# A change to a kernel

A Trainium2 kernel in raw Bass. Each change is traced through the code before it is run; then its result is given, and at the end why.

## The inputs

From the reference program:

~~~python
D_MODEL = 1024
BATCH = 1
SEQ = 256
DEPTH = 1
DEC_BATCH = 8
DEC_SEQ = 4
PAST_LEN = 2048
PAGE_SIZE = 128
D_MIX = D_MODEL
D_CONV = D_MIX // 2
D_POOL = D_MIX - D_CONV
CONV_HEADS = 8
CONV_W = 3
POOL_WINDOWS = (2, 4, 8, 16)
N_POOL_GROUPS = len(POOL_WINDOWS)
POOL_GROUP = D_POOL // N_POOL_GROUPS
POOL_BUF = max(POOL_WINDOWS) - 1
D_IN = 3 * D_CONV + D_POOL
N_EXPERTS = 32
TOP_K = 4
D_FF = D_MODEL
SWIGLU_LIMIT = 7.0
SWIGLU_ALPHA = 1.702
EPS = 1e-5
kernel_name = "hymba_conv_pool_moe_step"
_drawn_inputs = setup_inputs
def setup_inputs(seed: int = 0) -> dict:
    key = jax.random.key(seed)
    ks = jax.random.split(key, 20)
    f = jnp.float32
    n = lambda k, s, sc: jax.random.normal(k, s, f) * sc
    return {
        "x_prompt": n(ks[0], (BATCH, SEQ, D_MODEL), 1.0),
        "x_sample": n(ks[1], (DEC_BATCH, DEC_SEQ, D_MODEL), 1.0),
        "state_conv": n(ks[2], (DEPTH, DEC_BATCH, CONV_W - 1, D_CONV), 1.0),
        "state_pool": n(ks[3], (DEPTH, DEC_BATCH, POOL_BUF, D_POOL), 1.0),
        "norm_mix_g": 1.0 + n(ks[4], (DEPTH, D_MODEL), 0.01),
        "w_in": n(ks[5], (DEPTH, D_MODEL, D_IN), D_MODEL ** -0.5),
        "conv_w": n(ks[6], (DEPTH, CONV_W, D_CONV), CONV_W ** -0.5),
        "pool_w": n(ks[7], (DEPTH, N_POOL_GROUPS, POOL_GROUP, POOL_GROUP), POOL_GROUP ** -0.5),
        "pool_scale": 1.0 + n(ks[8], (DEPTH, D_POOL), 0.1),
        "w_out": n(ks[9], (DEPTH, D_MIX, D_MODEL), D_MIX ** -0.5),
        "norm_ffn_g": 1.0 + n(ks[10], (DEPTH, D_MODEL), 0.01),
        "router_w": n(ks[11], (DEPTH, D_MODEL, N_EXPERTS), D_MODEL ** -0.5),
        "router_b": n(ks[12], (DEPTH, N_EXPERTS), 0.01),
        "exp_w1": n(ks[13], (DEPTH, N_EXPERTS, D_MODEL, 2 * D_FF), D_MODEL ** -0.5),
        "exp_b1": n(ks[14], (DEPTH, N_EXPERTS, 2 * D_FF), 0.01),
        "exp_w2": n(ks[15], (DEPTH, N_EXPERTS, D_FF, D_MODEL), D_FF ** -0.5),
        "exp_b2": n(ks[16], (DEPTH, N_EXPERTS, D_MODEL), 0.01),
        "final_norm_g": 1.0 + n(ks[17], (D_MODEL,), 0.01),
    }
def setup_inputs(seed=0):
    import zlib
    import numpy as np
    out = dict(_drawn_inputs(seed))
    spreads = {}
    factors = {'router_b': 2.938, 'exp_b1': 8.0, 'exp_b2': 8.0, 'final_norm_g': 5.725}
    for name, (base, spread) in spreads.items():
        noise = np.random.default_rng([zlib.crc32(name.encode()), seed]).standard_normal(out[name].shape)
        drawn = base * np.exp(spread * noise) if base else spread * noise
        out[name] = __import__('jax').numpy.asarray(drawn.astype(out[name].dtype))
    for name, factor in factors.items():
        out[name] = (out[name] * factor).astype(out[name].dtype)
    return out
~~~

## The kernel

This version passes the check below. Parts that the changes do not touch are left out, as marked.

~~~python
from contextlib import ExitStack
import concourse.bass as bass
from concourse import mybir
F32 = mybir.dt.float32
F32R = mybir.dt.float32r
I32 = mybir.dt.int32
U32 = mybir.dt.uint32
ALU = mybir.AluOpType
ACT = mybir.ActivationFunctionType
AX = mybir.AxisListType
P = 128
BANK = 512
# ... lines 13 to 18 left out
SLOTS = 64
# ... lines 20 to 23 left out
        self.sem, self.base, self.n = sem, 0, 0
    def inc(self, instruction, by=1):
# ... lines 26 to 29 left out
def hybrid_moe_layer(nc, x_prompt, x_sample, state_conv, state_pool, norm_mix_g, w_in, conv_w,
# ... lines 31 to 33 left out
    _, NP, D = x_prompt.shape
    NB, NT, _ = x_sample.shape
    NS = NB * NT
# ... lines 37 to 39 left out
    E = router_w.shape[2]
    F = exp_w2.shape[2]
    KD = D // P
    KC = DC // P
    NTILE = (T + P - 1) // P
    rows = [min(P, T - P * t) for t in range(NTILE)]
# ... lines 46 to 55 left out
    CY = CL - CB
    ctx = ExitStack()
    with ctx:
        def sb(name, shape, dt=F32):
            return ctx.enter_context(nc.sbuf_tensor(name, shape, dt))
        def sem(name):
            return ctx.enter_context(nc.semaphore(name))
        ring = sb("ring", [P, UNITS, 2, CHUNK])
        ring_at = nc.sbuf_base - 4 * UNITS * 2 * CHUNK
# ... lines 65 to 70 stand in the diff
        bias_at = nc.sbuf_base - 4 * 3 * BANK
# ... lines 72 to 78 stand in the diff
        pick_table = sb("pick_table", [P, E + 2])
        pick_logits = sb("pick_logits", [P, E + 1])
        ident = sb("ident", [P, P])
        before = sb("before", [P, P])
        ones = sb("ones", [P, P])
        slot_id = sb("slot_id", [P, SLOTS])
        vecs = sb("vecs", [P, 5 * KD])
        router_g = sb("router_g", [P, KD, E])
        bias_e = sb("bias_e", [P, E])
# ... lines 88 to 92 left out
        rms = sb("rms", [P, 3, NTILE])
# ... lines 94 to 99 left out
        combine = sb("combine", [P, NTILE, E + 2])
        rank = sb("rank", [P, NTILE, E + 2])
# ... lines 102 to 105 left out
        psum = ctx.enter_context(nc.psum_tensor("psum", [P, 8, BANK], F32))
# ... lines 107 to 147 left out
        z_pool_parts = nc.alloc_sbuf_tensor_at("z_pool_parts", [P, NG, 2 * T], F32R, offset=ring_at + 4 * (back_half + KD * D + KC * CL))
        bias_parts = nc.alloc_sbuf_tensor_at("bias_parts", [P, 3, BANK], F32R, offset=bias_at)
        extra = flat_work[:, 6 * D:8 * D]
# ... lines 151 to 153 left out
        gain_rows = extra[0:KD // 2, 1536:1536 + 2 * P]
        cache_rows = extra[:, 1024:1024 + DC]
        bias_high = [nc.alloc_sbuf_tensor_at(f"bias_high{i}", [P, BANK], F32R, offset=work_at + 4 * own)
# ... lines 157 to 164 stand in the diff
        z_conv = flat_h[:, 0:KC * T].rearrange("p (k n) -> p k n", k=KC)
        z_conv_parts = nc.alloc_sbuf_tensor_at("z_conv_parts", [P, KC, 2 * T], F32R, offset=work_at + 4 * KC * T)
        HIGH, LOW = slice(0, T), slice(T, 2 * T)
        OUT_BLOCKS = [(k, n) for ks in (range(KC, KD), range(KC)) for n in range(YN) for k in ks]
        IN_BLOCKS = 4 * KD
        conv_rows = sum_a[0:NB * CB].rearrange("p k n -> p (k n)")[:, 0:DC]
        pool_rows = sum_b[0:NB * PB].rearrange("p k n -> p (k n)")[:, 0:DPL]
        last_at = 6 * D + 768
        last_v = last_at + KC * NB * CB
        last_s = last_v + NG * PB
        u_last = flat_work[:, last_at:last_v].rearrange("p (k n) -> p k n", k=KC)
        v_first = flat_work[:, last_v:last_s].rearrange("p (k n) -> p k n", k=NG)
        v_last = flat_work[:, last_s:last_s + NG * NS].rearrange("p (k n) -> p k n", k=NG)
# ... lines 178 to 184 stand in the diff
            return (m + KC) % KD
        FINAL_DVE = ((0, 0), (2, 1), (0, 1))
        FINAL_ACT = ((1, 0), (1, 1), (2, 0))
        LAST_BANKS = (6, 7, 2, 3, 4, 5)
# ... lines 189 to 195 stand in the diff
        FIRST_SQUARES, LAST_SQUARES = NTILE, 3 * NTILE
        G_MIX, CONV_W, SCALE, G_FFN = 0, KD, KD + 3 * KC, 2 * KD + 2 * KC
# ... lines 198 to 222 left out
        cache_stored = sem("cache_stored")
# ... lines 224 to 256 left out
        x_rest_copied = sem("x_rest_copied")
        cache_ready = sem("cache_ready")
        shifted_ready = sem("shifted_ready")
        exp_ready = sem("exp_ready")
        mask_ready = sem("mask_ready")
# ... lines 262 to 267 stand in the diff
        bias_high_ready = sem("bias_high_ready")
        bias_step = sem("bias_step")
        first_ready = sem("first_ready")
        first_read = sem("first_read")
# ... lines 272 to 274 left out
        gated_ready = sem("gated_ready")
        g_ready = sem("g_ready")
# ... lines 277 to 298 left out
        final_act = sem("final_act")
        final_dve = sem("final_dve")
# ... lines 301 to 306 stand in the diff
            return v[:, :, begin:end].rearrange("p k (b t) -> p k b t", b=NB)[:, :, :, pad:pad + NT]
        def samples(v):
            return v[:, :, NP:T].rearrange("p k (b t) -> p k b t", b=NB)
        def natural(v, a):
            return v.rearrange("p (a q j) -> p a q j", a=a, j=2)
        def permuted(v, a):
            return v.rearrange("p (a j q) -> p a q j", a=a, j=2)
        def reg(engine, value, top):
            return value if isinstance(value, int) else engine.snap(value, min_val=0, max_val=top)
# ... lines 316 to 326 left out
        def _(sp):
            nc.sync.dma_start(x_acc[0:NS, 2, :], x_sample.rearrange("b t d -> (b t) d")).then_inc(x_landed[2], 16)
            nc.sync.dma_start(x_acc[:, 0, :], x_prompt[0][0:P, :]).then_inc(x_landed[0], 16)
            nc.sync.dma_start(x_acc[:, 1, :], x_prompt[0][P:2 * P, :]).then_inc(x_landed[1], 16)
            for j, col in enumerate(IN_COLUMNS):
                w_in_cols = w_in[0][:, col * DC:(col + 1) * DC].rearrange("(k p) n -> p k n", p=P)
                if j == 0:
# ... lines 334 to 337 left out
                    for src, at_row in ((conv_w[0].rearrange("w (k c) -> (w k) c", c=P), CONV_W),
                                        (pool_scale[0].rearrange("(k c) -> k c", c=P), SCALE),
                                        (norm_ffn_g[0].rearrange("(k c) -> k c", c=P), G_FFN)):
                        nc.sync.dma_start(vec_rows[at_row:at_row + src.shape[0], :], src).then_inc(vecs_landed, 16)
# ... lines 342 to 347 left out
            for part in range(2):
                for c in range(W1N):
                    row = 2 * E * (c % 2) + E * part
                    nc.sync.dma_start(bias_rows[row:row + E, c // 2, :],
                                      exp_b1[0][:, c * BANK:(c + 1) * BANK]).then_inc(bias_landed, 16)
                for c in range(YN):
                    row = 2 * E * c + E * part
                    nc.sync.dma_start(bias_rows[row:row + E, 2, :],
                                      exp_b2[0][:, c * BANK:(c + 1) * BANK]).then_inc(bias_landed, 16)
# ... lines 357 to 430 left out
            def store_half(t, n):
                own = slice(n * BANK, (n + 1) * BANK)
                nc.sync.dma_start(y_prompt[0][t * P:(t + 1) * P, own], x_norm[:, t, own]).then_inc(stored, 16)
# ... lines 434 to 441 left out
            nc.sync.dma_start(y_sample.rearrange("b t d -> (b t) d"), x_norm[0:NS, 2, :]).then_inc(stored, 16)
# ... lines 443 to 445 left out
        def _(pe):
            mm = nc.tensor.matmul
# ... lines 448 to 465 left out
            for j in range(4):
# ... lines 467 to 474 left out
                for k in range(KD):
                    if j == 0 and k == 0:
                        pe.wait_ge(x_low_ready, 1)
                    elif j == 0:
# ... lines 479 to 484 left out
                        if k == 7:
# ... lines 486 to 500 left out
                            nc.tensor.transpose(psum[:, 2, 0:4 * KD], vec_rows[:], ident[0:4 * KD, 0:4 * KD]).then_inc(front_t, 1)
# ... lines 502 to 517 left out
                    if KD * j + k in LOW_ON_DVE:
                        pe.wait_ge(dve_low_ready, LOW_ON_DVE.index(KD * j + k) + 1)
# ... lines 520 to 592 left out
            def add_b1(h, b, banks=range(W1N)):
                pe.wait_ge(picked_b1, 2 * h + b + 1)
                for c in banks:
                    own = slice(2 * E * (c % 2), 2 * E * (c % 2 + 1))
                    mm(psum[:, c, :], pick_b1[own], bias_parts[own, c // 2, :], start=True, stop=False,
                       skip_group_check=True)
            def add_b2(h, b, y_bank=4):
                pe.wait_ge(picked_b2, 2 * h + b)
                for c in range(YN):
# ... lines 602 to 627 stand in the diff
                    for k in range(4):
                        at_col = (4 * c + k) * P
                        last = nc.tensor.transpose(psum[:, 6 + c, k * P:(k + 1) * P],
                                                   gathered_rows[:, at_col:at_col + P], ident[:])
                    last.then_inc(gt_ready, 1)
            def turn_back(h, b):
                pe.wait_ge(gated_ready, 2 * h + b + 1)
# ... lines 635 to 645 left out
            def turn_caches():
# ... lines 647 to 649 left out
                for i in range(KC):
                    own = slice(i * P, (i + 1) * P)
# ... lines 652 to 656 left out
            def first_product(h, b, i, j, first=False, late=False):
# ... lines 658 to 660 left out
                    pe.wait_ge(landed[slot], 96 * h + 32 * (at_unit // UNITS + 1))
                for c in range(W1N):
                    if late and c == W1N - 1:
# ... lines 664 to 670 stand in the diff
                    last.then_inc(used, 1)
            def second_product(h, b, at_unit, i, h8=None, thirds=False, y_bank=4, between=None):
                slot = at_unit % UNITS
# ... lines 674 to 696 left out
            def spread_tile(h, b, j):
# ... lines 698 to 707 left out
                mm(psum[0:rows[t], 6 + j % 2, :], z, y_low[:, c, :], start=False, stop=True).then_inc(spread, 1)
            def period(h, b, first=False, spreads=True, final=False):
                direct = first and isinstance(h, int)
                second = isinstance(h, int) and h + b == 1
                if not direct:
# ... lines 713 to 715 left out
                else:
                    add_b1(h, b, (2,))
# ... lines 718 to 726 stand in the diff
                        elif not first:
                            pe.wait_ge(h_t_read, 4 * h + 2 * b)
                        turn_back(h, b)
                    for j in range(2):
# ... lines 731 to 739 stand in the diff
                    if second and i == 1:
                        turn_caches()
# ... lines 742 to 753 left out
            def last_tile(h8, j, bank, start):
# ... lines 755 to 757 left out
                mm(psum[0:rows[t], bank, :], z, y_low[:, c, :], start=False, stop=True).then_inc(spread, 1)
# ... lines 759 to 781 left out
            def round_of(r):
                h0 = reg(nc.tensor, r * HALF, ROUNDS * HALF)
                if isinstance(r, int):
                    pe.wait_ge(bias_step, 6)
                    pe.wait_ge(x_half_copied, 2)
                    pe.wait_ge(x_norm_ready, 2)
                    add_b1(0, 0, range(2))
                    keep_awake(3, ident[:], bank=7)
                    pe.wait_ge(x_norm_ready, NTILE)
# ... lines 791 to 816 left out
        def _(act):
            A = nc.scalar.activation
# ... lines 819 to 825 left out
            def high_parts(first, end):
                for c in range(first, end):
# ... lines 828 to 846 left out
                    A(w_high[:, c % 3, :], block, ACT.Copy).then_inc(w_high_ready, 1)
            def high_x(first, end):
                for k in range(first, end):
                    act.wait_ge(x_t_ready, k + 1)
                    A(x_parts[:, 0, k, :], psum[:, k % 4, 0:T], ACT.Copy,
                      scale=vecs[:, G_MIX + k:G_MIX + k + 1]).then_inc(x_high_ready, 1)
# ... lines 853 to 874 left out
            for g in range(NG):
                A(z_pool_parts[:, g, HIGH], psum[:, 4 + g, 0:T], ACT.Copy,
                  scale=vecs[:, SCALE + g:SCALE + g + 1]).then_inc(z_pool_high_ready, 1)
            high_parts(IN_BLOCKS, IN_BLOCKS + 2)
            for i in range(3 + NB):
# ... lines 880 to 882 left out
                if i < 9:
                    part, q = divmod(i, 3)
                    if q == 0:
                        A(bias_high[part][:], bias_rows[:, part, :], ACT.Copy).then_inc(bias_high_ready, 1)
                    else:
                        if q == 1:
                            act.wait_ge(bias_high_ready, part + 1)
                        own = slice(2 * E * (q - 1), 2 * E * (q - 1) + E)
# ... lines 891 to 894 left out
            for m in range(KD):
# ... lines 896 to 898 left out
                A(x1_sq[:, m, :], x1_t[:, m, :], ACT.Square).then_inc(x1_sq_ready, 1)
            act.wait_ge(logit_parts_ready, 1)
            A(logit_parts, psum[:, 7, 0:T], ACT.Copy).then_inc(logit_parts_read, 1)
            def copy_half(t):
                act.wait_ge(x1_turned, t + 1)
                A(x_acc[0:rows[t], t, 0:BANK], psum[0:rows[t], TURNED_BANKS[0][t], :], ACT.Copy).then_inc(x_half_copied, 1)
            def norm_x(n, t):
                A(permuted(x_norm[0:rows[t], t, n * BANK:(n + 1) * BANK], 2),
                  natural(psum[0:rows[t], TURNED_BANKS[n][t], :], 2), ACT.Copy,
                  scale=rms[0:rows[t], 1, t:t + 1]).then_inc(x_norm_ready, 1)
# ... lines 909 to 912 left out
            norm_x(0, 0)
            act.wait_ge(shifted_ready, 1)
            A(shifted[:], shifted[:], ACT.Exp).then_inc(exp_ready, 1)
# ... lines 916 to 932 stand in the diff
                    act.wait_ge(g_ready, 4 * h + 2 * b + i - 1)
                    A(gathered_rows[:, c * BANK:(c + 1) * BANK], psum[:, 6 + c, :], ACT.Copy).then_inc(g_read, 1)
            def copy_gathered_t(h, b):
# ... lines 936 to 942 stand in the diff
                    act.wait_ge(h_t_ready, 4 * h + 2 * b + c - 1)
                    A(h_t[:, 4 * c:4 * c + 4], psum[:, 6 + c, :], ACT.Copy).then_inc(h_t_read, 1)
            def copy_caches():
                act.wait_ge(cache_ready, 1)
                for at_row, n in ((0, CB), (32, NB * CB), (64, PB), (96, NS)):
                    last = A(cache_rows[at_row:at_row + n], psum[at_row:at_row + n, CACHE_BANK, :], ACT.Copy)
                last.then_inc(cache_read, 1)
            def sigmoids(h, b):
                for c in range(2):
                    act.wait_ge(gate_ready, 4 * h + 2 * b + c + 1)
                    A(sig[:, c, :], gate_act[:, c, :], ACT.Sigmoid, scale=SWIGLU_ALPHA).then_inc(sig_ready, 1)
            def high_y(h, b, at_used, y_bank=4):
                for c in range(YN):
# ... lines 956 to 959 left out
                    A(y_high[:, c, :], psum[:, y_bank + c, :], ACT.Copy, scale=gate_of[:, 1 - b:2 - b]).then_inc(y_high_ready, 1)
            def period(h, b, first=False, final=False):
                if not first:
                    copy_hidden_t(h, b)
# ... lines 964 to 969 stand in the diff
                if not first:
                    act.wait_ge(back_read, 2 * h + b)
# ... lines 972 to 974 left out
                act.wait_ge(back_read, 2 * h8)
                high_y(h8, 0, 12 * h8, y_bank=0)
# ... lines 977 to 984 stand in the diff
                    copy_gathered_t(h0, 0)
                period(h0, 0, first=True)
# ... lines 987 to 1000 left out
            for j in LAST_ORDER:
                c, t = divmod(j, NTILE)
                own = (slice(0, rows[t]), t, slice(c * BANK, (c + 1) * BANK))
                if j in LAST_ADDS:
                    act.wait_ge(last_added, LAST_ADDS.index(j) + 1)
                    src = x_acc[own]
                else:
                    act.wait_ge(spread, 12 * h8 - 5 + j)
                    src = psum[0:NS, LAST_BANKS[j], :]
# ... lines 1010 to 1013 left out
            for i, (t, n) in enumerate(FINAL_ACT):
# ... lines 1015 to 1018 left out
                own = (slice(0, rows[t]), t, slice(n * BANK, (n + 1) * BANK))
                A(x_norm[own], x_norm[own], ACT.Copy, scale=rms[0:rows[t], 2, t:t + 1]).then_inc(final_act, 1)
            act.wait_ge(final_dve, len(FINAL_DVE))
            nc.scalar.dma_start(y_prompt[0][0:P, BANK:2 * BANK], x_norm[:, 0, BANK:2 * BANK]).then_inc(stored, 16)
        @block.vector
        def _(dve):
# ... lines 1025 to 1060 left out
            def low_x(k):
                dve.wait_ge(x_high_ready, k + 1)
                V.scalar_tensor_tensor(out=x_parts[:, 1, k, :], in0=psum[:, k % 4, 0:T],
                                       scalar=vecs[:, G_MIX + k:G_MIX + k + 1],
                                       in1=x_parts[:, 0, k, :].bitcast(F32), op0=ALU.mult,
                                       op1=ALU.subtract).then_inc(x_low_ready, 1)
            def raw_x(k):
                V.tensor_copy(x_raw[:, k, :], psum[:, k % 4, 0:T]).then_inc(x_raw_ready, 1)
            def low_part(c):
                dve.wait_ge(w_high_ready, c + 1)
                V.tensor_tensor(w_low[:, c // KD, c % KD, :], w_in_sb[:, c // KD, c % KD, :],
                                w_high[:, c % 3, :].bitcast(F32), ALU.subtract).then_inc(dve_low_ready, 1)
# ... lines 1073 to 1086 left out
            V.tensor_copy(u_pad[:, :, CS:CL].rearrange("p k (b t) -> p k b t", b=NB)[:, :, :, 0:CB],
                          psum[:, 0, 0:KC * NB * CB].rearrange("p (k b t) -> p k b t", k=KC, b=NB)).then_inc(front_t_read, 1)
            V.tensor_copy(v_pad[:, :, PS:PL].rearrange("p k (b t) -> p k b t", b=NB)[:, :, :, 0:PB],
                          psum[:, 1, :].rearrange("p (k n) -> p k n", k=NG)[:, :, 0:NB * PB]
                          .rearrange("p k (b t) -> p k b t", b=NB)).then_inc(front_t_read, 1)
# ... lines 1092 to 1097 left out
            then(V.tensor_copy(rms_b[:, NP:T], psum[:, 6, T:T + NS]))
            V.tensor_tensor(rms_sq, rms_b, rms_b, ALU.mult).then_inc(rms_b_ready, 1)
# ... lines 1100 to 1102 left out
            rms_s = rms_b[:, NP:T].rearrange("p (b t) -> p b t", b=NB).unsqueeze(1).to_broadcast([P, KC, NB, NT])
            V.tensor_tensor(v_pad[:, :, PB:PB + NP], psum[:, 4:8, 0:NP], over_heads(rms_b[:, 0:NP]), ALU.mult)
            V.tensor_tensor(tails(v_pad, PS, PL, PB), samples(psum[:, 4:8, :]), rms_s, ALU.mult).then_inc(proj_read, 1)
# ... lines 1106 to 1112 stand in the diff
            for g in range(NG):
                last = V.tensor_tensor(sums[g][:, g, PB:PB + 16], sums[g][:, g, PB:PB + 16], fix[:, g, :], ALU.mult)
            then(last)
            for g, w in enumerate(WINDOWS):
                last = V.scalar_tensor_tensor(out=p_t[:, g, PB:PL], in0=sums[g][:, g, PB:PL], scalar=1.0 / w,
                                              in1=v_pad[:, g, PB:PL], op0=ALU.mult, op1=ALU.subtract)
            last.then_inc(pooled, 1)
            dve.wait_ge(w_mix_used, 2 * KD)
            V.tensor_tensor(c_gate, psum[:, 0:4, 0:T], rms_sq.unsqueeze(1).to_broadcast([P, KC, T]),
                            ALU.mult).then_inc(proj_read, 1)
            dve.wait_ge(proj_read, 2)
            V.tensor_copy(v_first, v_pad[:, :, NP:NP + PB])
            V.tensor_copy(v_last.rearrange("p k (b t) -> p k b t", b=NB), tails(v_pad, PS, PL, PB)).then_inc(last_ready, 1)
            dve.wait_ge(w_mix_used, 3 * KD)
            V.tensor_tensor(u_pad[:, :, CB:CB + NP], psum[:, 4:8, 0:NP], c_gate[:, :, 0:NP], ALU.mult)
            V.tensor_tensor(tails(u_pad, CS, CL, CB), samples(psum[:, 4:8, :]), samples(c_gate), ALU.mult).then_inc(proj_read, 1)
            dve.wait_ge(proj_read, 3)
            for w in range(3):
                for j in range(KC):
                    wcol = vecs[:, CONV_W + KC * w + j:CONV_W + KC * w + j + 1]
                    src = u_pad[:, j, w:w + CY]
# ... lines 1134 to 1141 left out
            for g in range(NG):
                dve.wait_ge(z_pool_high_ready, g + 1)
                V.scalar_tensor_tensor(out=z_pool_parts[:, g, LOW], in0=psum[:, 4 + g, 0:T],
                                       scalar=vecs[:, SCALE + g:SCALE + g + 1],
                                       in1=z_pool_parts[:, g, HIGH].bitcast(F32),
                                       op0=ALU.mult, op1=ALU.subtract).then_inc(z_pool_low_ready, 1)
            dve.wait_ge(w_mix_used, IN_BLOCKS)
            V.tensor_tensor(z_conv[:, :, 0:NP], psum[:, 0:4, 0:NP], conv_y[:, :, 0:NP], ALU.mult)
            V.tensor_tensor(samples(z_conv), samples(psum[:, 0:4, :]), tails(conv_y, CS, CL, 0), ALU.mult).then_inc(z_conv_made, 1)
# ... lines 1151 to 1153 left out
            V.tensor_tensor(z_conv_parts[:, :, LOW], z_conv, z_conv_parts[:, :, HIGH].bitcast(F32),
                            ALU.subtract).then_inc(z_conv_low_ready, 1)
            V.tensor_copy(u_first, u_pad[:, :, NP:NP + CB])
            V.tensor_copy(u_last.rearrange("p k (b t) -> p k b t", b=NB), tails(u_pad, CS, CL, CB)[:, :, :, NT - CB:NT]).then_inc(last_ready, 1)
# ... lines 1158 to 1162 left out
            for i in range(3):
                dve.wait_ge(bias_high_ready, i + 1)
                for q in (1, 3):
                    own = slice(E * q, E * (q + 1))
# ... lines 1167 to 1175 left out
            def own(table, pair):
                return table[:, :, bass.ds(pair * 2, 2)].unsqueeze(3).to_broadcast([P, NTILE, 2, SLOTS])
            def build_place(h, b, pair):
                if not (isinstance(h, int) and h + b == 0):
                    dve.wait_ge(gated_ready, 2 * h + b)
                ids = slot_id[:].unsqueeze(1).unsqueeze(1).to_broadcast([P, NTILE, 2, SLOTS])
                V.tensor_tensor(place[:], ids, own(rank, pair), ALU.is_equal).then_inc(place_ready, 1)
# ... lines 1183 to 1196 left out
            V.tensor_tensor(shifted[:], logits[:, :, 0:E], top8[:, :, 0:1].to_broadcast([P, NTILE, E]),
                            ALU.subtract).then_inc(shifted_ready, 1)
# ... lines 1199 to 1210 left out
            then(V.scalar_tensor_tensor(out=rank[:, :, 0:E],
                                        in0=psum[:, 3, 256:256 + NTILE * E].rearrange("p (t e) -> p t e", t=NTILE),
                                        scalar=1.0, in1=mask[:, 0:NTILE, :], op0=ALU.add, op1=ALU.mult))
# ... lines 1214 to 1218 left out
            V.tensor_tensor(combine[:, :, 0:E], combine[:, :, 0:E], denom[:].unsqueeze(2).to_broadcast([P, NTILE, E]),
                            ALU.mult).then_inc(combine_ready, 1)
# ... lines 1221 to 1227 stand in the diff
                V.tensor_tensor(x_acc[0:rows[t], t, c * BANK:(c + 1) * BANK],
                                x_acc[0:rows[t], t, c * BANK:(c + 1) * BANK],
# ... lines 1230 to 1234 left out
            def activate(h, b, at_used):
# ... lines 1236 to 1241 left out
                for c in range(2):
                    dve.wait_ge(sig_ready, 4 * h + 2 * b + c + 1)
                    V.tensor_tensor(sig[:, c, :], gate_act[:, c, :], sig[:, c, :], ALU.mult).then_inc(glu_ready, 1)
                for c in range(2):
                    dve.wait_ge(glu_ready, 4 * h + 2 * b + c + 1)
                    dve.wait_ge(lin_ready, 4 * h + 2 * b + c + 1)
                    V.scalar_tensor_tensor(out=gate_act[:, c, :].rearrange("p (j q) -> p q j", j=4),
                                           in0=psum[:, 2 + c, :].rearrange("p (q j) -> p q j", j=4), scalar=1.0,
                                           in1=sig[:, c, :].rearrange("p (q j) -> p q j", j=4),
                                           op0=ALU.add, op1=ALU.mult).then_inc(h_ready, 1)
            def low_y(h, b, y_bank=4):
                for c in range(YN):
                    dve.wait_ge(y_high_ready, 4 * h + 2 * b - 1 + c)
                    V.scalar_tensor_tensor(out=y_low[:, c, :], in0=psum[:, y_bank + c, :], scalar=gate_of[:, 1 - b:2 - b],
                                           in1=y_high[:, c, :].bitcast(F32), op0=ALU.mult,
                                           op1=ALU.subtract).then_inc(y_low_ready, 1)
            def period(h, b, pair, first=False, spreads=True, final=False):
# ... lines 1259 to 1261 left out
                        add_spread(h, b, j)
                if not final:
# ... lines 1264 to 1270 stand in the diff
                copy_back(h, b)
                if not final:
                    build_gated(h + b, 1 - b, pair + 1)
                if not first:
                    V.tensor_copy(pick_b2[:], picked(pair - 1)).then_inc(picked_b2, 1)
                activate(h, b, 12 * h + (8 if b else 4 if first else 2))
# ... lines 1277 to 1284 stand in the diff
                for j in range(YN * NTILE):
                    add_spread(h8, 0, j)
                low_y(h8, 0, y_bank=0)
                for j in LAST_ADDS if end else range(YN * NTILE):
# ... lines 1289 to 1293 left out
                    own = x_acc[0:rows[t], t, c * BANK:(c + 1) * BANK]
                    V.tensor_tensor(own, own, psum[0:rows[t], LAST_BANKS[j], :], ALU.add).then_inc(last_added, 1)
            def round_of(r):
                h0 = reg(nc.vector, r * HALF, ROUNDS * HALF)
                if not isinstance(r, int):
                    finish(h0)
                    V.tensor_copy(pick_b1[:], picked(0)).then_inc(picked_b1, 1)
                    V.tensor_scalar(slot_id[:], slot_id[:], float(SLOTS), None, ALU.add).then_inc(slot_step, 1)
# ... lines 1302 to 1304 left out
                if isinstance(r, int):
                    dve.wait_ge(most_read, 1)
                    then(V.tensor_scalar(more_f[:], most[:], float(SLOTS), None, ALU.is_gt))
                    for r_more in range(2, ROUNDS):
# ... lines 1309 to 1316 stand in the diff
                period(h0, 1, 1, spreads=False)
                with nc.vector.Fori(1, HALF - 1) as m:
# ... lines 1319 to 1330 left out
            dve.wait_ge(squares, FIRST_SQUARES + LAST_ORDER.index(2) + 1)
            V.tensor_tensor(x_norm[0:NS, 2, 0:BANK], psum[0:NS, LAST_BANKS[2], :], gain[0:NS, 0:BANK],
                            ALU.mult).then_inc(sample_gained, 1)
# ... lines 1334 to 1337 left out
            for t, n in FINAL_DVE:
                own = (slice(0, rows[t]), t, slice(n * BANK, (n + 1) * BANK))
                V.scalar_tensor_tensor(out=x_norm[own], in0=x_acc[own], scalar=rms[0:rows[t], 2, t:t + 1],
                                       in1=gain[own[0], own[2]], op0=ALU.mult, op1=ALU.mult).then_inc(final_dve, 1)
        @block.gpsimd
        def _(pool):
# ... lines 1344 to 1357 left out
            def first_rms():
# ... lines 1359 to 1361 left out
                G.tensor_tensor(rms[:, 0, :], rms[:, 0, :], half[:], ALU.pow).then_inc(rms_ready, 1)
            for c in range(4 * KD):
# ... lines 1364 to 1368 left out
                G.tensor_tensor(w_low[:, c // KD, c % KD, :], w_in_sb[:, c // KD, c % KD, :],
                                w_high[:, c % 3, :].bitcast(F32), ALU.subtract).then_inc(w_low_ready, 1)
            for c, (k, n) in enumerate(OUT_BLOCKS, IN_BLOCKS):
                cols = slice(n * BANK, (n + 1) * BANK)
                pool.wait_ge(w_high_ready, c + 1)
                G.tensor_tensor(w_out_low[:, k, cols], w_out_sb[:, k, cols], w_high[:, c % 3, :].bitcast(F32),
                                ALU.subtract).then_inc(w_low_ready, 1)
            pool.wait_ge(mean_ready, 1)
            G.tensor_tensor(rms[:, 1, :], rms[:, 1, :], half[:], ALU.pow).then_inc(rms_ready, 1)
            pool.wait_ge(cache_read, 1)
            nc.gpsimd.dma_start(new_conv_prompt[0, 0], cache_rows[0:CB]).then_inc(cache_stored, 16)
            nc.gpsimd.dma_start(new_conv_sample[0].rearrange("b j c -> (b j) c"),
                                cache_rows[32:32 + NB * CB]).then_inc(cache_stored, 16)
            nc.gpsimd.dma_start(new_pool_prompt[0, 0], cache_rows[64:64 + PB]).then_inc(cache_stored, 16)
            for b in range(NB):
                nc.gpsimd.dma_start(new_pool_sample[0, b, PB - NT:PB, :],
                                    cache_rows[96 + b * NT:96 + (b + 1) * NT]).then_inc(cache_stored, 16)
            pool.wait_ge(g_final_landed, 16)
            for t, n in GAINED:
                pool.wait_ge(last_added, LAST_ADDS.index(NTILE * n + t) + 1)
                own = (slice(0, rows[t]), t, slice(n * BANK, (n + 1) * BANK))
                G.tensor_tensor(x_norm[own], x_acc[own], gain[own[0], own[2]], ALU.mult).then_inc(gained, 1)
            pool.wait_ge(rms_ready, 3)
            G.tensor_tensor(rms[:, 2, :], rms[:, 2, :], half[:], ALU.pow).then_inc(rms_ready, 1)
# ... lines 1393 to 1412 left out
~~~

## The check

Each version is built for the chip and then run in the instruction-level simulator with its race detector on. The run must end, and the outputs must be finite and agree with the reference within bounds. A version can fail by a data race, a semaphore race, a deadlock, NaN or inf, wrong values, a read of memory that it has not written, or a refusal by the build. The simulator fills memory that was never written with NaN and refuses most reads of bytes that still belong to an earlier tile.

## Change 1, to the kernel above

~~~diff
--- before.py
+++ after.py
@@ -65,6 +65,7 @@
         back_half = 2 * 2 * CHUNK
         x_acc = sb("x_acc", [P, NTILE, D])
         x_norm = sb("x_norm", [P, NTILE, D])
+        x_norm_at = nc.sbuf_base - 4 * NTILE * D
         work = sb("work", [P, 8, D])
         work_at = nc.sbuf_base - 4 * 8 * D
         bias_rows = sb("bias_rows", [P, 3, BANK])
@@ -72,7 +73,7 @@
         gain = sb("gain", [P, D])
         back = sb("back", [P, 2, T], F32R)
         gate_of = sb("gate_of", [P, 2])
-        place = sb("place", [P, NTILE, 2, SLOTS])
+        place = sb("place", [P, NTILE, 2, SLOTS], F32R)
         gated = sb("gated", [P, NTILE, 2, SLOTS])
         pick_b1 = sb("pick_b1", [P, 2, SLOTS], F32R)
         pick_b2 = sb("pick_b2", [P, 2, SLOTS], F32R)
@@ -157,8 +158,11 @@
                      for i, own in enumerate((2 * 2 * KC * T - KC * T, 2 * 2 * KC * T - KC * T + BANK, 6 * D + 1536))]
         gate_act = work[:, 0, :].rearrange("p (b n) -> p b n", b=2)
         sig = work[:, 1, :].rearrange("p (b n) -> p b n", b=2)
-        gathered_rows = work[:, 2, :]
-        gathered_t = work[:, 3:5, :].rearrange("p s (k e n) -> p s k e n", k=KD, e=2)
+        x_high = nc.alloc_sbuf_tensor_at("x_high", [P, 2, D], F32R, offset=work_at + 4 * 2 * D)
+        x_high_samples = nc.alloc_sbuf_tensor_at("x_high_samples", [P, D], F32R, offset=work_at + 4 * D)
+        x_low = nc.alloc_sbuf_tensor_at("x_low", [P, NTILE, D], F32R, offset=x_norm_at)
+        gathered_t = work[:, 4, :].rearrange("p (k e n) -> p k e n", k=KD, e=2)
+        gathered_rows = work[:, 7, :]
         h_t = work[:, 5, :].rearrange("p (k e n) -> p k e n", k=KD, e=2)
         y_high = nc.alloc_sbuf_tensor_at("y_high", [P, YN, BANK], F32R, offset=work_at + 4 * 6 * D)
         y_low = nc.alloc_sbuf_tensor_at("y_low", [P, YN, BANK], F32R, offset=work_at + 4 * 7 * D)
@@ -178,7 +182,7 @@
         u_first = ramp[:, 0:KC * CB].rearrange("p (k n) -> p k n", k=KC)
         assert last_s + NG * NS <= 6 * D + 1024
         squared = (w2_flat[:, conv_at:conv_at + D], gain[:], w2_flat[:, conv_at:conv_at + D])
-        LOW_ON_DVE = (0, 14)
+        LOW_ON_DVE = (0,)
         IN_COLUMNS = (3, 1, 2, 0)
         IN_BANKS = (4, 0, 4, 0)
         def mix_bank(m):
@@ -189,7 +193,7 @@
         LAST_ADDS = (0, 1, 3, 4, 5)
         LAST_ORDER = (0, 2, 1, 3, 4, 5)
         GAINED = ((1, 0), (1, 1))
-        FIRST_BANKS = (7, 3, 6, 4, 5, 7, 4, 5)
+        FIRST_BANKS = (7, 3, 6, 4)
         CACHE_BANK = 5
         TURNED_BANKS = ((0, 1, 2), (4, 5, 6))
         REST_ORDER = (2, 0, 1)
@@ -262,6 +266,11 @@
         ranks_ready = sem("ranks_ready")
         combine_ready = sem("combine_ready")
         x_norm_ready = sem("x_norm_ready")
+        x_high_made = sem("x_high_made")
+        x_low_made = sem("x_low_made")
+        right_ready = sem("right_ready")
+        right_read = sem("right_read")
+        right_t_ready = sem("right_t_ready")
         most_read = sem("most_read")
         counts_ready = sem("counts_ready")
         g_final_landed = sem("g_final_landed")
@@ -301,6 +310,8 @@
         block = ctx.enter_context(nc.Block())
         def gather_order(h, b):
             return (0, 1) if isinstance(h, int) and h + b == 1 else (1, 0)
+        def high_of(t):
+            return x_high_samples[0:NS] if t == 2 else x_high[:, t, :]
         def lows_on_pool(c):
             return c + 1 - sum(own <= c for own in LOW_ON_DVE)
         def tails(v, begin, end, pad):
@@ -602,26 +613,42 @@
                     own = slice(2 * E * c, 2 * E * (c + 1))
                     mm(psum[:, y_bank + c, :], pick_b2[own], bias_parts[own, 2, :], start=True, stop=False,
                        skip_group_check=True)
+            def gather_half(c):
+                own = slice(c * BANK, (c + 1) * BANK)
+                for t in range(2):
+                    mm(psum[:, 6 + c, :], place[:, t], x_high[:, t, own], start=(t == 0), stop=False)
+                for t in range(2):
+                    mm(psum[:, 6 + c, :], place[:, t], x_low[:, t, own], start=False, stop=False)
+                return mm(psum[:, 6 + c, :], place[0:2 * NS, 2], x_low[0:2 * NS, 2, own], start=False, stop=True)
             def gather(h, b):
                 pe.wait_ge(place_ready, 2 * h + b + 1)
+                if isinstance(h, int) and h + b == 1:
+                    pe.wait_ge(x_low_made, 2 * NTILE)
                 for c in gather_order(h, b):
                     if c == 0:
                         pe.wait_ge(back_read, 2 * h + b)
-                    for t in range(NTILE):
-                        last = mm(psum[:, 6 + c, :], place[0:rows[t], t], x_norm[0:rows[t], t, c * BANK:(c + 1) * BANK],
-                                  start=(t == 0), stop=(t == NTILE - 1))
-                    last.then_inc(g_ready, 1)
+                    gather_half(c).then_inc(g_ready, 1)
             def gather_first(k):
                 if k >= 2:
                     turned = min(k - 1, NTILE)
                     pe.wait_ge(x_norm_ready, NTILE + turned)
                     pe.wait_ge(x_rest_copied, turned)
-                if FIRST_BANKS[k] in FIRST_BANKS[:k]:
-                    pe.wait_ge(first_read, FIRST_BANKS.index(FIRST_BANKS[k]) + 1)
                 for t in range(NTILE):
                     last = mm(psum[:, FIRST_BANKS[k], 0:P], x_norm[0:rows[t], t, k * P:(k + 1) * P],
-                              place[0:rows[t], t], start=(t == 0), stop=(t == NTILE - 1))
+                              place[0:rows[t], t].bitcast(F32), start=(t == 0), stop=(t == NTILE - 1))
                 last.then_inc(first_ready, 1)
+            def gather_right():
+                pe.wait_ge(x_rest_copied, NTILE)
+                pe.wait_ge(x_low_made, NTILE)
+                pe.wait_ge(x_high_made, NTILE + 1)
+                pe.wait_ge(first_read, 1)
+                gather_half(1).then_inc(right_ready, 1)
+            def turn_right():
+                pe.wait_ge(right_read, 1)
+                for k in range(4):
+                    last = nc.tensor.transpose(psum[:, 7, k * P:(k + 1) * P],
+                                               gathered_rows[:, BANK + k * P:BANK + (k + 1) * P], ident[:])
+                last.then_inc(right_t_ready, 1)
             def turn_gathered(h, b):
                 for c in range(2):
                     pe.wait_ge(g_read, 4 * h + 2 * b)
@@ -664,7 +691,7 @@
                         pe.wait_ge(first_read, 2)
                         add_b1(h, b, (c,))
                     for e in range(2):
-                        last = mm(psum[e * SLOTS:(e + 1) * SLOTS, c, :], gathered_t[:, b, 2 * i + j, e, :],
+                        last = mm(psum[e * SLOTS:(e + 1) * SLOTS, c, :], gathered_t[:, 2 * i + j, e, :],
                                   ring_w1[:, slot, e, j, c * BANK:(c + 1) * BANK],
                                   start=False, stop=(i == 3 and j == 1), skip_group_check=True)
                 if j == 1:
@@ -718,9 +745,9 @@
                 if not (first or second):
                     turn_hidden(h, b)
                 for i in range(4):
-                    if direct and i > 0:
-                        gather_first(2 * i)
-                        gather_first(2 * i + 1)
+                    if direct and i == 1:
+                        gather_first(2)
+                        gather_first(3)
                     if i == 2:
                         if spreads:
                             pe.wait_ge(spread_read, 12 * h + 6 * b - 6)
@@ -731,9 +758,13 @@
                         if direct:
                             pe.wait_ge(first_read, 2 * i + j + 1)
                         first_product(h, b, i, j, first, late=direct and i + j == 0)
+                        if direct and i == 1 and j == 0:
+                            gather_right()
                         if spreads and 2 * i + j < 3:
                             spread_tile(h, b, 4 * i + 2 * j)
                             spread_tile(h, b, 4 * i + 2 * j + 1)
+                    if direct and i == 1:
+                        turn_right()
                     if second and i == 0:
                         pe.wait_ge(gt_read, 2)
                         turn_hidden(h, b)
@@ -916,17 +947,23 @@
             norm_x(0, 1)
             norm_x(0, 2)
             copy_half(2)
-            def gain_gathered(b, k, src):
-                return A(gathered_t[:, b, k], src.rearrange("p (e n) -> p e n", e=2), ACT.Copy,
+            def gain_gathered(k, src):
+                return A(gathered_t[:, k], src.rearrange("p (e n) -> p e n", e=2), ACT.Copy,
                          scale=vecs[:, G_OWN + k:G_OWN + k + 1])
             def copy_first(k):
                 act.wait_ge(first_ready, k + 1)
-                gain_gathered(0, k, psum[:, FIRST_BANKS[k], 0:P]).then_inc(first_read, 1)
+                gain_gathered(k, psum[:, FIRST_BANKS[k], 0:P]).then_inc(first_read, 1)
             copy_first(0)
             copy_first(1)
             for i, t in enumerate(REST_ORDER):
                 act.wait_ge(x1_turned, NTILE + 1 + i)
-                norm_x(1, t)
+                A(permuted(high_of(t)[:, BANK:D], 2), natural(psum[0:rows[t], TURNED_BANKS[1][t], :], 2), ACT.Copy,
+                  scale=rms[0:rows[t], 1, t:t + 1]).then_inc(x_norm_ready, 1)
+            for t in REST_ORDER:
+                act.wait_ge(x_norm_ready, t + 1)
+                A(high_of(t)[:, 0:BANK], x_norm[0:rows[t], t, 0:BANK], ACT.Copy).then_inc(x_high_made, 1)
+            act.wait_ge(x_high_made, 1)
+            A(x_low[NS:2 * NS, 2, :], high_of(2).bitcast(F32), ACT.Copy).then_inc(x_high_made, 1)
             nc.scalar.dma_start(gain[:], final_norm_g[None, :].to_broadcast([P, D])).then_inc(g_final_landed, 16)
             def copy_gathered(h, b):
                 for i, c in enumerate(gather_order(h, b)):
@@ -936,7 +973,7 @@
                 for c in range(2):
                     act.wait_ge(gt_ready, 4 * h + 2 * b + c - 1)
                     for k in range(4):
-                        last = gain_gathered(b, 4 * c + k, psum[:, 6 + c, k * P:(k + 1) * P])
+                        last = gain_gathered(4 * c + k, psum[:, 6 + c, k * P:(k + 1) * P])
                     last.then_inc(gt_read, 1)
             def copy_hidden_t(h, b):
                 for c in range(2):
@@ -964,6 +1001,8 @@
                 if isinstance(h, int) and h + b == 1:
                     copy_caches()
                 sigmoids(h, b)
+                if isinstance(h, int) and h + b == 1:
+                    act.wait_ge(cache_stored, 16 * (3 + NB))
                 if not final:
                     copy_gathered(h + b, 1 - b)
                     copy_gathered_t(h + b, 1 - b)
@@ -977,8 +1016,13 @@
             def round_of(r):
                 h0 = reg(nc.scalar, r * HALF, ROUNDS * HALF)
                 if isinstance(r, int):
-                    for k in range(2, KD):
-                        copy_first(k)
+                    copy_first(2)
+                    copy_first(3)
+                    act.wait_ge(right_ready, 1)
+                    A(gathered_rows[:, BANK:D], psum[:, 7, :], ACT.Copy).then_inc(right_read, 1)
+                    act.wait_ge(right_t_ready, 1)
+                    for k in range(4):
+                        gain_gathered(4 + k, psum[:, 7, k * P:(k + 1) * P]).then_inc(first_read, 1)
                 else:
                     finish(h0)
                     copy_gathered(h0, 0)
@@ -1106,7 +1150,6 @@
             dve.wait_ge(proj_read, 1)
             then(V.tensor_tensor(sum_a[:, :, 1:PL], v_pad[:, :, 1:PL], v_pad[:, :, 0:PL - 1], ALU.add))
             then(V.tensor_tensor(sum_b[:, 1:4, 3:PL], sum_a[:, 1:4, 3:PL], sum_a[:, 1:4, 1:PL - 2], ALU.add))
-            low_part(LOW_ON_DVE[1])
             then(V.tensor_tensor(sum_a[:, 2:4, 7:PL], sum_b[:, 2:4, 7:PL], sum_b[:, 2:4, 3:PL - 4], ALU.add))
             then(V.tensor_tensor(sum_b[:, 3, 15:PL], sum_a[:, 3, 15:PL], sum_a[:, 3, 7:PL - 8], ALU.add))
             sums = (sum_a, sum_b, sum_a, sum_b)
@@ -1221,7 +1264,7 @@
             dve.wait_ge(combine_ready, 1)
             def build_gated(h, b, pair):
                 dve.wait_ge(place_ready, 2 * h + b + 1)
-                V.tensor_tensor(gated[:], place[:], own(combine, pair), ALU.mult).then_inc(gated_ready, 1)
+                V.tensor_tensor(gated[:], place[:].bitcast(F32), own(combine, pair), ALU.mult).then_inc(gated_ready, 1)
             def add_spread(h, b, j):
                 c, t = divmod(j, NTILE)
                 dve.wait_ge(spread, 12 * h + 6 * b - 11 + j)
@@ -1264,7 +1307,12 @@
                     dve.wait_ge(used, at_first)
                     V.tensor_copy(pick_b1[:], picked(pair + 1)).then_inc(picked_b1, 1)
                     if first and isinstance(h, int):
-                        dve.wait_ge(first_ready, KD)
+                        dve.wait_ge(first_ready, 4)
+                        for i, t in enumerate(REST_ORDER):
+                            dve.wait_ge(x_high_made, i + 1)
+                            V.tensor_tensor(x_low[0:rows[t], t, 0:BANK], x_norm[0:rows[t], t, 0:BANK],
+                                            high_of(t)[:, 0:BANK].bitcast(F32), ALU.subtract).then_inc(x_low_made, 1)
+                        dve.wait_ge(right_ready, 1)
                     else:
                         dve.wait_ge(g_ready, 4 * h + 2 * b)
                     build_place(h + b, 1 - b, pair + 1)
@@ -1277,8 +1325,6 @@
                 if final:
                     dve.wait_ge(used, 12 * h + 9)
                     V.tensor_copy(pick_b2[:], picked(PAIRS - 1)).then_inc(picked_b2, 1)
-                if isinstance(h, int) and h + b == 1:
-                    dve.wait_ge(cache_stored, 16 * (3 + NB))
                 if not first:
                     low_y(h, b)
             def finish(h8, end=False):
@@ -1309,8 +1355,17 @@
                         then(V.scalar_tensor_tensor(out=more_f[:], in0=most[:], scalar=float(r_more * SLOTS),
                                                     in1=more_f[:], op0=ALU.is_gt, op1=ALU.add))
                     V.tensor_copy(more_i[:], more_f[:]).then_inc(counts_ready, 1)
+                    V.tensor_copy(place[NS:2 * NS, 2], place[0:NS, 2].bitcast(F32))
+                    V.tensor_copy(rank[NS:2 * NS, 2, 0:E], rank[0:NS, 2, 0:E])
                     for i, t in enumerate(REST_ORDER):
                         dve.wait_ge(x_norm_ready, NTILE + 1 + i)
+                        for a in range(2):
+                            last = V.scalar_tensor_tensor(
+                                out=permuted(x_low[0:rows[t], t, BANK:D], 2)[:, a],
+                                in0=natural(psum[0:rows[t], TURNED_BANKS[1][t], :], 2)[:, a],
+                                scalar=rms[0:rows[t], 1, t:t + 1], in1=permuted(high_of(t)[:, BANK:D].bitcast(F32), 2)[:, a],
+                                op0=ALU.mult, op1=ALU.subtract)
+                        last.then_inc(x_low_made, 1)
                         V.tensor_copy(x_acc[0:rows[t], t, BANK:2 * BANK],
                                       psum[0:rows[t], TURNED_BANKS[1][t], :]).then_inc(x_rest_copied, 1)
                 period(h0, 0, 0, first=True, spreads=False)
~~~

### Trace

1. The diff, hunk by hunk.
 - `x_norm_at` is taken after `x_norm`; `place` becomes F32R.
 - New views: `x_high` (work rows 2-3), `x_high_samples` (row 1, also `sig`), `x_low` (all of `x_norm`). `gathered_t` becomes one buffer in row 4; `gathered_rows` moves to row 7, also `y_low` and `cache_rows`.
 - `LOW_ON_DVE` loses 14; `FIRST_BANKS` becomes (7, 3, 6, 4); five semaphores are added.
 - PE: `gather_half`, `gather_right`, `turn_right` in bank 7; `gather_first` runs only for k = 0..3.
 - ACT: writes high parts, copies samples to `x_low[NS:2*NS, 2]`, gets the `cache_stored` wait, and has a new right-half path.
 - DVE: one `low_part` goes; `x_low` is written in two halves; rows 32:64 of tile 2 of `place` and `rank` are copied; the `cache_stored` wait goes.

2. Sizes. NP=256, NS=32, T=288, rows (128, 128, 32), D=1024. No `sb` allocation grows. `x_low` is 3*1024 words, exactly `x_norm`. `x_high` covers work words 2048..4095, the sample view 1024..2047. `nc.sbuf_base - 4 * NTILE * D` is read straight after `x_norm`, so the offset is right.

3. Does the split sum to x? Tiles 0 and 1 add `place × x_high` and `place × x_low`. Tile 2 uses one K=64 product: rows 0:32 of `x_low` hold lows, rows 32:64 the highs by `A(x_low[NS:2 * NS, 2, :], high_of(2)...)`. This needs `place[32:64, 2]` equal to `place[0:32, 2]`. The first gather has `V.tensor_copy(place[NS:2 * NS, 2], ...)`; later ones compute from `rank`, whose rows 32:64 are copied for columns 0:E. Later rounds alter `slot_id`, not `rank`, so the duplicate survives.

4. Are those DVE copies ordered after their sources? `rank` was written under `then(...)`. The `then(V.tensor_scalar(more_f...))` sits between the printed setup and the copy, so any earlier `place` write is complete. The call of `build_place(0, 0, 0)` is in left-out lines, but the first gathers already need it and the hunk shows no such call after the copy. PE's `gather_first` reads only `place[0:32, 2]`, disjoint from rows 32:64.

5. Right half of tile order (2, 0, 1). ACT writes `high_of(t)[:, BANK:D]` and raises `x_norm_ready` to 4, 5, 6. DVE waits 4+i, reads bank 6, 4, 5, writes `x_low` right, then raises `x_rest_copied`. ACT is finished with each bank before DVE reads it. The `permuted` pattern is the old `norm_x` one; DVE takes it in two 3-D pieces with one PSUM input. The unrounded product minus the rounded high is the intended low.

6. Left half. ACT waits `x_norm_ready` t+1 (at most 3), copies `x_norm` left into high, and raises `x_high_made` 1, 2, 3; the sample copy makes 4. Its wait for 1 follows tile 2, and the right half of that tile was written by an earlier ACT instruction. ScalarE's queue is strict FIFO by the Trainium skill's TensorE page. DVE overwrites `x_norm` left only after `first_ready` 4, so all four `gather_first` reads have ended, and after `x_high_made` i+1, so ACT's read has ended. `x_low_made` reaches 3, then 6.

7. `gather_right` waits `x_rest_copied` 3, `x_low_made` 3, `x_high_made` 4, `first_read` 1. Its operands are the right columns alone. The 4 covers the ACT writes and the 3 the DVE writes. `gather(0, 1)` additionally waits `x_low_made` 6, which implies the left highs, and the sample highs were already waited for. No byte is read unwritten.

8. Banks. `gather_first(2)` takes bank 6 after tile 2 is turned out; `gather_first(3)` takes bank 4 after tile 0. Bank 7: `gather_first(0)` read by ACT (`first_read` 1), then `gather_half(1)`, ACT copy (`right_read`), `turn_right`, ACT's four reads (`first_read` 5..8), then `gather(0, 1)` after PE has waited for 8. Does bank 5 lose its old guard? The `x_rest_copied` 3 wait in `gather_right` supplies it. The TensorE page says MATMULs start and complete in program order, so the waits cover later products.

9. Deadlock in period (0, 0)? PE: i=0 waits `first_read` 1, 2; i=1 runs gathers 2 and 3, waits 3, product, `gather_right`, waits 4, product, `turn_right`; i=2 waits 5. ACT: copies 2 and 3 give 4, waits `right_ready`, raises `right_read`, waits `right_t_ready`, then 5..8. DVE waits `first_ready` 4, `x_high_made` and `right_ready`, none needing its own later work. `build_place(0, 1)` thus follows every read of the first `place`. No cycle appears. The value of `at_first` is left out but unchanged.

10. One `gathered_t` buffer: can ACT overwrite it under PE? `copy_gathered_t(h + b, 1 - b)` follows `sigmoids(h, b)`, which needs `gate_ready`; DVE's `activate` receives `12 * h + (8 if b else 4 if first else 2)` as its used count. For the first period that is four uses, one per i, all first products. The body of `activate` is partly left out; independently, `gt_ready` comes from transposes whose place depends on `g_ready` and the waits around it. That placement is left out, so this closure rests on the `at_used` argument.

11. Row 7: `gathered_rows` against `y_low`. Spread tiles read `y_low` at 2*i+j < 3, before the first products end, so `copy_gathered` after `sigmoids` finds them finished. `low_y` waits `y_high_ready`, which ACT raises after `copy_gathered_t` waited for both `gt_ready` halves, so the transposes have read. At a new round, `gather(h0, 0)` needs `place_ready`; DVE calls `finish(h0)` first, and its additions wait for the spreads.

12. Row 7 against `cache_rows` (words 0:512). `copy_caches` runs in period (0, 1), after `gt_ready` for the gather of (0, 1). The DMAs read until `cache_stored` 16*11; three plus eight DMAs are printed. ACT now waits for it before `copy_gathered`, and `low_y` inherits it through `y_high_ready`. Pool only needs `cache_read`, raised earlier, so no loop forms.

13. Row 1: `sig` over `x_high_samples`. The last reader on DVE is the left-half subtraction, before `activate` raises `gate_ready`; ACT's own read raises `x_high_made` to 4, which PE waits for before `right_ready`, and DVE waits for `right_ready` before `activate`. Rows 2-3 have no printed later writer. Were they free at first write? `z_conv_parts` (1152..3455) is read before x1 exists. `bias_high` ends at word 4479 and its reads precede PE's `bias_step` 6, ahead of `first_ready`. Views in left-out lines cannot be placed.

14. `LOW_ON_DVE` has one entry; `lows_on_pool` and PE's index lookup derive from it, and Pool's loop covers block 14. The `then` calls around the removed call remain. Left-out ACT lines freeing `w_high` cannot be checked.

15. Operand types. F32R products read `place`, `x_high`, `x_low`, each written through an F32R name. `gather_first` pairs F32 `x_norm` with bitcast `place`; `build_gated` bitcasts too. Partition starts are 0 or 32, and the crossing copies have one input.

16. Weighing. No fault was found. The riskiest access is the overwrite of `x_norm` left by `x_low` while first gathers read it, closed by `dve.wait_ge(first_ready, 4)`; next is row 7, closed by the moved `cache_stored` wait. Residual doubt lies in left-out aliases of work and in the transposes' placement. The forecast is a pass.

Verdict before the run: it passes the check (chance of passing: 77 in 100).

### Result

The version passed the check.

## Why change 1 passed

A near version failed with a data race:

~~~text
RaceCondition: Serialization hazard (Vector (DVE) instruction with SBUF inputs in different quadrants then Vector (DVE) read through the second SBUF read interface): the earlier instruction is DVE instruction #166 and engine DVE is only synchronized with DVE instructions through #161 when the current instruction issues; the earlier instruction's two SBUF tensor inputs start in different quadrants (groups of 32 partitions), the current one has two SBUF tensor inputs or may run in a two-port perf mode (trn2: and reads a quadrant of the earlier one's second input), and the engine does not wait until it is empty before any instruction after the earlier one, the current one included: it can hang. [cut]
~~~

From that version to this one (the hunks that bear on the fault; one other is left out):

~~~diff
--- before.py
+++ after.py
@@ -160,4 +160,5 @@
         sig = work[:, 1, :].rearrange("p (b n) -> p b n", b=2)
         x_high = nc.alloc_sbuf_tensor_at("x_high", [P, 2, D], F32R, offset=work_at + 4 * 2 * D)
+        x_high_samples = nc.alloc_sbuf_tensor_at("x_high_samples", [P, D], F32R, offset=work_at + 4 * D)
         x_low = nc.alloc_sbuf_tensor_at("x_low", [P, NTILE, D], F32R, offset=x_norm_at)
         gathered_t = work[:, 4, :].rearrange("p (k e n) -> p k e n", k=KD, e=2)
@@ -310,4 +311,6 @@
         def gather_order(h, b):
             return (0, 1) if isinstance(h, int) and h + b == 1 else (1, 0)
+        def high_of(t):
+            return x_high_samples[0:NS] if t == 2 else x_high[:, t, :]
         def lows_on_pool(c):
             return c + 1 - sum(own <= c for own in LOW_ON_DVE)
@@ -638,4 +641,5 @@
                 pe.wait_ge(x_rest_copied, NTILE)
                 pe.wait_ge(x_low_made, NTILE)
+                pe.wait_ge(x_high_made, NTILE + 1)
                 pe.wait_ge(first_read, 1)
                 gather_half(1).then_inc(right_ready, 1)
@@ -954,11 +958,11 @@
             for i, t in enumerate(REST_ORDER):
                 act.wait_ge(x1_turned, NTILE + 1 + i)
-                high = x_low[NS:2 * NS, 2, BANK:D] if t == 2 else x_high[:, t, BANK:D]
-                A(permuted(high, 2), natural(psum[0:rows[t], TURNED_BANKS[1][t], :], 2), ACT.Copy,
+                A(permuted(high_of(t)[:, BANK:D], 2), natural(psum[0:rows[t], TURNED_BANKS[1][t], :], 2), ACT.Copy,
                   scale=rms[0:rows[t], 1, t:t + 1]).then_inc(x_norm_ready, 1)
             for t in REST_ORDER:
                 act.wait_ge(x_norm_ready, t + 1)
-                high = x_low[NS:2 * NS, 2, 0:BANK] if t == 2 else x_high[:, t, 0:BANK]
-                A(high, x_norm[0:rows[t], t, 0:BANK], ACT.Copy).then_inc(x_high_made, 1)
+                A(high_of(t)[:, 0:BANK], x_norm[0:rows[t], t, 0:BANK], ACT.Copy).then_inc(x_high_made, 1)
+            act.wait_ge(x_high_made, 1)
+            A(x_low[NS:2 * NS, 2, :], high_of(2).bitcast(F32), ACT.Copy).then_inc(x_high_made, 1)
             nc.scalar.dma_start(gain[:], final_norm_g[None, :].to_broadcast([P, D])).then_inc(g_final_landed, 16)
             def copy_gathered(h, b):
@@ -1307,7 +1311,6 @@
                         for i, t in enumerate(REST_ORDER):
                             dve.wait_ge(x_high_made, i + 1)
-                            high = x_low[NS:2 * NS, 2, 0:BANK] if t == 2 else x_high[:, t, 0:BANK]
                             V.tensor_tensor(x_low[0:rows[t], t, 0:BANK], x_norm[0:rows[t], t, 0:BANK],
-                                            high.bitcast(F32), ALU.subtract).then_inc(x_low_made, 1)
+                                            high_of(t)[:, 0:BANK].bitcast(F32), ALU.subtract).then_inc(x_low_made, 1)
                         dve.wait_ge(right_ready, 1)
                     else:
~~~

The easiest break is in the tile 2 subtraction on DVE. Its samples sit in rows 0:32, while the K=64 product needs their high copy in rows 32:64 of `x_low`. The near version let DVE read that copy directly: `high = x_low[NS:2 * NS, 2, 0:BANK] if t == 2`, so the `tensor_tensor` had `x_norm` starting in quadrant 0 and `high` in quadrant 1.

`REST_ORDER` is (2, 0, 1), so the tile 0 subtraction comes next. It reads two SBUF inputs over 128 partitions, quadrant 1 included, and waits only on ACT's `x_high_made`. The message gives only numbers, and they fit this pair: `first_ready` 4 implies `x_rest_copied` 2 through `gather_first(3)`, and counting from that tile 0 copy as #161, tile 1's three instructions and the `pick_b1` copy are #162 to #165, so the tile 2 subtraction is #166. The PSUM-fed `scalar_tensor_tensor` has only one SBUF tensor input, so it is not such an instruction.

The rule is in the message and in the Trainium skill's VectorE page: an instruction with two SBUF tensor inputs starting in different quadrants, followed by an exposed read through the second interface that shares a quadrant, can hang.

Here `return x_high_samples[0:NS] if t == 2 else x_high[:, t, :]` puts both inputs at partition 0. The move to rows 32:64 is ACT's one-input copy, `A(x_low[NS:2 * NS, 2, :], high_of(2).bitcast(F32), ACT.Copy)`, and `pe.wait_ge(x_high_made, NTILE + 1)` covers it before `gather_right`.

The trace in hindsight. The forecast was right. Step 15 came nearest to the deciding fact with "the crossing copies have one input", but it never set the start quadrants of the two-input subtraction side by side, and step 16 ranked other accesses as riskiest.

Step 13 is false: "`bias_high` ends at word 4479". That is the end of the second view (3968..4479); the third starts at 6 * 1024 + 1536 = 7680 and ends at 8191, exactly the right half of the new `gathered_rows`. PE's `bias_step` wait for 6 precedes the gathers, so the outcome stands.

Steps 10, 13 and 14 leaned on left-out lines. The pass shows no race in the simulator there and settles nothing about the chip.

To carry over. When a change duplicates rows into another 32-partition quadrant, compare the start partitions of both SBUF tensor inputs of every VectorE instruction that reads the duplicate, and check whether the next VectorE instruction waits on it.
